# A change to a kernel

A Trainium2 kernel in raw Bass. Each change is traced through the code before it is run; then its result is given, and at the end why.

## The inputs

From the reference program:

~~~python
D_MODEL = 1024
BATCH = 1
SEQ = 512
DEPTH = 1
HG_HEADS = 8
HG_DK = 128
HG_DV = D_MODEL // HG_HEADS
HG_CHUNK = 64
RET_HEADS = 8
RET_DV = D_MODEL // RET_HEADS
RET_DK = RET_DV // 2
RET_CHUNK = 128
ROPE_BASE = 10000.0
EPS = 1e-6
HG_Q = HG_HEADS * HG_DK
HG_V = HG_HEADS * HG_DV
RET_Q = RET_HEADS * RET_DK
RET_V = RET_HEADS * RET_DV
SPLITS = [HG_Q, HG_Q, HG_V, HG_V, RET_Q, RET_Q, RET_V, RET_V, D_MODEL, D_MODEL]
D_IN = sum(SPLITS)
DEPTH_2 = 2
N_A_LAYERS = DEPTH_2 // 2
N_B_LAYERS = DEPTH_2 - N_A_LAYERS
CONV_WIDTH = 31
HEAD_DIM = 64
N_HEADS = D_MODEL // HEAD_DIM
N_KV_HEADS = N_HEADS // 4
GROUP = N_HEADS // N_KV_HEADS
WINDOW = 128
BLOCK = 128
N_BUCKETS = 32
MAX_DISTANCE = 128
D_FF = -(-8 * D_MODEL // (3 * 256)) * 256
NEG_INF = -1e30
_drawn_inputs = setup_inputs
def setup_inputs(seed=0):
    out = dict(first_inputs(seed))
    for name, value in second_inputs(seed + 1).items():
        if name != "x":
            out[name + "_2"] = value
    return out
def setup_inputs(seed=0):
    import zlib
    import numpy as np
    out = dict(_drawn_inputs(seed))
    spreads = {}
    factors = {'norm_g': 3.268,
     'b_ada': 3.12,
     'hg_lb_logits': 7.003,
     'hg_norm_g': 8.0,
     'ret_norm_g': 8.0,
     'conv_b_pw1_2': 3.627,
     'conv_ln_b_2': 3.868,
     'norm_kv_2': 4.274,
     'sinks_2': 8.0}
    for name, (base, spread) in spreads.items():
        noise = np.random.default_rng([zlib.crc32(name.encode()), seed]).standard_normal(out[name].shape)
        drawn = base * np.exp(spread * noise) if base else spread * noise
        out[name] = __import__('jax').numpy.asarray(drawn.astype(out[name].dtype))
    for name, factor in factors.items():
        out[name] = (out[name] * factor).astype(out[name].dtype)
    return out
~~~

## The kernel

This version passes the check below. Parts that the changes do not touch are left out, as marked.

~~~python
from contextlib import ExitStack
import numpy as np
import concourse.bass as bass
from concourse import mybir
F32 = mybir.dt.float32
F32R = mybir.dt.float32r
I32 = mybir.dt.int32
ACT = mybir.ActivationFunctionType
ALU = mybir.AluOpType
AX_X = mybir.AxisListType.X
P = 128
T = 512
D = 1024
KC = D // P
NT = T // P
# ... lines 16 to 23 left out
TAPS = 31
# ... lines 25 to 35 left out
FF_ORDER, FF_STARTS = ff_order()
FF_PAIRS = len(FF_ORDER)
FF_MIXES = sum(FF_PARTS[:MIXED_PARTS]) // 2
HALF = KC // 2
TH = T // 2
PAIRED = tuple(c + h * HALF for c in range(HALF) for h in range(2))
AH = 16
KVH = 4
HD = 64
BAND = 256
# ... lines 46 to 48 left out
DVE_CHUNKS = (0, 2, 3, 4)
POOL_CHUNK = 1
SHARED_CHUNK = 2
SHARED_AT = 29
PART_CHUNK = 4
PART_AT = 16
PE_FIRST = 4
PE_CONV = KC - PE_FIRST
POOL_TAPS_FROM = 6
POOL_TAPS = [(POOL_CHUNK, k) for k in range(TAPS)] + [(SHARED_CHUNK, k) for k in range(SHARED_AT, TAPS)]
TAP_BANKS = (0, 2, 3)
TAP_RUNS = (8, 10, 12, 12, 12, 12, 12)
def tap_schedule():
    stop = {c: {SHARED_CHUNK: SHARED_AT, PART_CHUNK: PART_AT}.get(c, TAPS) for c in DVE_CHUNKS}
    done, bank, last, order, runs, n = {c: 0 for c in DVE_CHUNKS}, {}, {}, [], [], 0
    free = list(TAP_BANKS)
    for upto in range(1, KC + 1):
        left = sum(stop[c] - done[c] for c in DVE_CHUNKS)
        run = []
        for _ in range(TAP_RUNS[upto - 1] if upto < KC else left):
            new = [c for c in DVE_CHUNKS if c < upto and c not in bank and c not in order]
# ... lines 70 to 78 left out
                free.append(bank.pop(c))
                order.append(c)
# ... lines 81 to 86 stand in the diff
SPREAD = (TAP_SETS - 1) * FOLD + T
FIRST_SETS = (PART_AT // FOLD,) + (0,) * (PE_CONV - 1)
# ... lines 89 to 107 left out
VEC = {}
# ... lines 109 to 113 left out
    VEC[_name] = _at
    _at += _n
VECS = _at
# ... lines 117 to 121 left out
class Steps:
    def __init__(self, eng, sem):
        self.eng, self.sem = eng, sem
# ... lines 125 to 130 left out
    def mark(self, ins):
        ins.then_inc(self.sem, 1)
        self.local += 1
        return self.local
    def wait(self, local=None):
        v = self.base + (self.local if local is None else local)
        self.eng.wait_ge(self.sem, v if self.i is None else self.i * self.per + v)
    def done(self, ins):
        self.mark(ins)
        self.wait()
def program(nc, weights, ada_in, xT, x_turned, vec_in, sinks_in, rel_in, ret_tab, lvl_in, eye_in, tri_in, hot_in, ident_in, taps_in,
            rel_scratch, glu_scratch, outT):
    ctx = ExitStack()
    with ctx:
        def sb(name, shape, dt=F32, where=ctx):
            return where.enter_context(nc.sbuf_tensor(name, shape, dt))
        def sem(name):
            return ctx.enter_context(nc.semaphore(name))
# ... lines 149 to 164 left out
        vec = sb("vec", [P, VECS])
        ones_r = sb("ones_r", [P, P], F32R)
        ones = ones_r[:].bitcast(F32)
        ident = sb("ident", [P, P])
        eps_col = sb("eps_col", [P, 1])
# ... lines 170 to 172 left out
        sq = sb("sq", [P, 2, T])
# ... lines 174 to 178 left out
        first = ExitStack()
# ... lines 180 to 218 left out
        first.close()
        second = ExitStack()
        sb("line_up", [P, XB_PAD], where=second)
# ... lines 222 to 227 stand in the diff
        conv_mem = ExitStack()
        packs = sb("packs", [P, PE_CONV, FOLD * TAP_SETS, GROUP], where=conv_mem)
        glu = sb("glu", [P, KC, GLU], where=conv_mem)
        tap_table = sb("tap_table", [P, PE_CONV * FOLD * TAP_SETS + GROUP], where=conv_mem)
        conv = sb("conv", [P, KC, T], where=conv_mem)
        fold = sb("fold", [P, P], where=conv_mem)
        early_mem = ExitStack()
        hot = sb("hot", [33, REACH + 1], where=early_mem)
        rel = sb("rel", [33, AH], where=early_mem)
# ... lines 237 to 242 stand in the diff
        sums = sb("sums", [P, 2, 2, 3, T], F32R, where=mix_mem)
        sum_hi, sum_lo = sums[:, :, 0], sums[:, :, 1]
        diff = sb("diff", [P, T], where=mix_mem)
        hid_top = sb("hid_top", [P, 4 * TH + 3 * 2 * TH], F32R, where=mix_mem)
        mix_mem.close()
        square_mem = ExitStack()
        sb("below_squares", [P, 3 * HALF * 2 * TH + 2 * 3 * T], where=square_mem)
        squares = sb("squares", [P, 6, T], where=square_mem)
        square_mem.close()
        attn_mem = ExitStack()
        bias = sb("bias", [P, AH, BAND], where=attn_mem)
# ... lines 254 to 268 left out
        gps = ctx.enter_context(nc.psum_tensor("gps", [P, SLOTS, T], F32))
        aps = ctx.enter_context(nc.psum_tensor("aps", [P, 4, T], F32))
# ... lines 271 to 281 left out
        product = sem("product")
        tap_added = sem("tap_added")
# ... lines 284 to 301 left out
        sq_ready = sem("sq_ready")
# ... lines 303 to 306 left out
        sum_done = sem("sum_done")
        rstd_ready = sem("rstd_ready")
# ... lines 309 to 334 left out
        glu_out = [sem(f"glu_out{m}") for m in range(PE_CONV)]
# ... lines 336 to 340 left out
        spread_in = [sem(f"spread_in{m}") for m in range(PE_CONV)]
        conv_full = sem("conv_full")
        conv_copied = sem("conv_copied")
# ... lines 344 to 350 stand in the diff
        part_added = sem("part_added")
        silu_done = sem("silu_done")
# ... lines 353 to 388 left out
        def vcol(name, c=0):
            return vec[:, VEC[name] + c:VEC[name] + c + 1]
        def vdyn(name, c):
            return vec[:, bass.ds(c + VEC[name], 1)]
# ... lines 393 to 401 left out
            size, h = P >> level, (P >> level) // 2
            return view(ap, h - 1, [[size, 2 * P // size], [2 * P + 1, 2], [0, h]])
# ... lines 404 to 409 stand in the diff
        rows_of = bass.AP(aps.ap().tensor, aps.ap().offset, [list(aps.ap().ap[0]), [T + P, NT], [1, P]])
        products = [hbuf[:, 0, :], hbuf[:, 1, :], hbuf[:, 2, :], sq[:, 0, :], sq[:, 1, :]]
# ... lines 412 to 414 left out
        EYE_BLOCK = P // 2
        RMS_MIX, RMS_FIRST, RMS_LN, RMS_FF0, RMS_ATTN, RMS_FF1, RMS_LAST = range(7)
# ... lines 417 to 423 stand in the diff
        LAST_ROWS = [(c, HALVES[0]) for c in range(KC - 2)] + [(c, slice(0, T)) for c in range(KC - 2, KC)] + [(c, HALVES[1]) for c in range(KC - 2)]
        LAST_BANKS = (gps[:, 3, 0:TH], gps[:, 0, TH:])
        X_MIX, X_CONV_IN, X_PW2, X_KV, X_Q = range(5)
        UP_SUM, UP_ROW, GATE_ROW = ((aps[:, 2, 0:TH], gps[:, 2, 0:TH]), (aps[:, 3, 0:TH], gps[:, 3, 0:TH]), (gps[:, 0, :], gps[:, 1, :]))
        UP_ROWS = (aps[:, 2:4, 0:TH], gps[:, 2:4, 0:TH])
        NORM_BANK = gps[:, 1, :]
        MIX_BANKS, BLOCK_BANKS = aps[:, 0:2, :], aps[:, 2:4, :]
        MIX_T2, MIX_T3, MIX_T1, MIX_T4 = (MIX_BANKS[:, n // 2, n % 2 * TH:(n % 2 + 1) * TH] for n in range(4))
        SQUARES = [sq[:, 0, :], sq[:, 1, :]] + [squares[:, n, :] for n in range(5)] + [hbuf[:, 0, :]]
        def staged(f):
            return gps[:, 0:2, :] if f % FF_PAIRS == 0 else aps[:, 0:2, :]
# ... lines 435 to 469 left out
        def _(sp):
# ... lines 471 to 485 left out
            sp.dma_start(sink[:], sinks_in.to_broadcast([P, AH])).then_inc(consts_in, 16)
# ... lines 487 to 532 left out
        def _(pool):
# ... lines 534 to 551 left out
            TT(lead_hi, mixed[:, 0, :], ones[:, 0:1].to_broadcast([P, T]), ALU.mult).then_inc(lead_high, 1)
# ... lines 553 to 560 left out
            def tap(i):
                c, k = POOL_TAPS[i]
                pool.wait_ge(product, i + 1)
                if i > 1:
                    pool.wait_ge(tap_added, i - 1)
                if c == SHARED_CHUNK and k == SHARED_AT:
                    pool.wait_ge(conv_done, TAPS_END.index(c) + 1)
                TT(conv[:, c, :], conv[:, c, :], products[(i - 1) % len(products)], ALU.add).then_inc(tap_added, 1)
            def taps(first, last):
                for i in range(max(first, 1), last):
                    tap(i)
            pool.wait_ge(both_ready, 1)
            for n in range(SLOTS, 2 * KC):
                w_low(START["pw1"] + n // SLOTS, n % SLOTS)
                if n >= POOL_TAPS_FROM:
                    taps(2 * (n - POOL_TAPS_FROM), 2 * (n - POOL_TAPS_FROM) + 2)
            at = 2 * (2 * KC - POOL_TAPS_FROM)
            taps(at, at + 3)
            w_low(START["pw2"], 0)
            taps(at + 3, at + 6)
            w_low(START["pw2"], 1)
            taps(at + 6, TAPS)
            total = hbuf[:, 3, :]
# ... lines 584 to 590 stand in the diff
            def lows(first, last):
                with pool.Fori(first, last) as i:
# ... lines 593 to 606 left out
            def add_squares(n, first, last):
                for m in range(first, last):
                    pool.wait_ge(sq_ready, KC * n + m + 1)
# ... lines 610 to 633 left out
        def _(act):
            own = Steps(act, act_own)
            def w_high(I, j):
                act.wait_ge(raw_in[j], I * 16 + 16)
                act.wait_ge(tile_done[j], I + 1)
                nc.scalar.copy(w_hi[:, j, :], w_raw[:, j, :]).then_inc(hi_ready[j], 1)
# ... lines 640 to 645 left out
            def tables():
                nc.scalar.preload_act_table_set(LN)
            def rms_square(n, c, src):
                if c >= 2:
                    act.wait_ge(sum_done, SUMS[n] - KC + c - 1)
                nc.scalar.activation(sq[:, c % 2, :], src, ACT.Square).then_inc(sq_ready, 1)
            def rms_finish(n, out=rstd, bank=aps[:, 0, :]):
                act.wait_ge(sum_done, SUMS[n])
                own.done(nc.scalar.activation(lnv[:], bank, ACT.Ln, bias=eps_col[:], scale=1.0 / D))
                nc.scalar.activation(out[:], lnv[:], ACT.Exp, scale=-0.5).then_inc(rstd_ready, 1)
            def gain_high(dst, c, gain):
                nc.scalar.mul(dst[:, c, :], res[:, c, :], gain(c)).then_inc(xh_ready, 1)
            act.dma_start(vec[:], vec_in).then_inc(vec_loaded, 16)
# ... lines 659 to 661 left out
            nc.scalar.activation(c_sigmoid[:], vec[:, VEC["c"]:VEC["c"] + KC], ACT.Sigmoid).then_inc(c_sig, 1)
            tables()
            for c in range(KC):
# ... lines 665 to 668 left out
                nc.scalar.activation(FIRST_SQUARES[c % len(FIRST_SQUARES)], x0[:, c, :], ACT.Square).then_inc(sq_ready, 1)
# ... lines 670 to 673 left out
            nc.scalar.activation(lbt[:, 2:4, :], lbt[:, 0:2, :], ACT.Exp).then_inc(lb_exp, 1)
            for c in range(KC):
                bank = shift_banks[c % len(shift_banks)]
                act.wait_ge(shift_parts, c + 1)
                nc.scalar.copy(shift_rows[:, c % 2, :], bank[:, 0:P]).then_inc(shift_copied, 1)
# ... lines 679 to 681 left out
                own.wait()
                nc.scalar.activation(xa_hi[:, c, :], hbuf[:, c % 4, :], ACT.Identity, bias=mod[:, c:c + 1]).then_inc(xh_ready, 1)
# ... lines 684 to 688 left out
            with act.Fori(0, PAIRS) as p:
# ... lines 690 to 697 left out
                def decays(e):
# ... lines 699 to 701 left out
                    nc.scalar.activation(hbuf[:, 1, :], cum[:, e, :], ACT.Exp).then_inc(decay_ready, 1)
                def keys_by_token(u, dst):
                    nc.scalar.copy(dst[:].rearrange("p n k -> p (n k)"), bank(u)[:, 0:3 * P]).then_inc(taken[u % 4], 1)
# ... lines 705 to 708 left out
                def head_rstd(e):
# ... lines 710 to 716 left out
                    for r, dst in enumerate((lnv, rstd)):
                        u = U_NORM[e][r]
                        act.wait_ge(taken[u % 4], p * USES[u % 4] + (u // 4 + 2))
                        nc.scalar.activation(dst[:], dst[:], ACT.Exp, scale=-0.5).then_inc(hnorm, 1)
# ... lines 721 to 724 left out
                for e in range(2):
                    nc.scalar.activation(sq[:, e, :], chunk(2 + e), ACT.Sigmoid).then_inc(q_sig, 1)
                tables()
                act.wait_ge(f_ready, p + 1)
                nc.scalar.activation(forget[:], forget[:], ACT.Ln).then_inc(logf_ready, 1)
# ... lines 730 to 746 left out
                for n in range(2):
# ... lines 748 to 751 left out
                    nc.scalar.copy(rqk[:, n, :], b).then_inc(evicted[2 + n], 1)
# ... lines 753 to 765 left out
                def gate_product(c, e, first):
                    b = chunk(c) if c < PAIR_CHUNKS - 1 else full(at(c), c % SLOTS)
                    if first:
# ... lines 769 to 771 left out
                        nc.scalar.activation(sq[:, e, :], b, ACT.Sigmoid).then_inc(gate_sig, 1)
                    else:
                        act.wait_ge(evicted[(c - 2) % SLOTS], at(c - 2) + 2)
                        nc.scalar.activation(sq[:, e, :], b, ACT.Sigmoid).then_inc(evicted[c % SLOTS], 1)
# ... lines 776 to 796 left out
            for c in range(KC):
                if c in (0, KC - 1):
                    act.wait_ge(mixed_ready, 2 * PAIRS + (0 if c == 0 else 1))
                nc.scalar.copy(xa_hi[:, c, :], mixed[:, c, :]).then_inc(m_hi, 1)
# ... lines 801 to 803 left out
            def residual(phase, n, gain=None, dst=None, double=None, first_ahead=0, chunks=KC):
                tables()
                for c in range(chunks):
# ... lines 807 to 816 left out
                    square.then_inc(sq_ready, 1)
            residual("w_out", RMS_FIRST, lambda c: conv_gain[:, c:c + 1], xb_hi, lambda c: vcol("final_g", c), first_ahead=1)
            ahead(START["pw1"], 0)
            act.wait_ge(sum_done, SUMS[RMS_FIRST])
            own.done(nc.scalar.activation(lnv[:], aps[:, 0, :], ACT.Ln, bias=eps_col[:], scale=1.0 / D))
            nc.scalar.activation(rstd[:], lnv[:], ACT.Exp, scale=-0.5)
            nc.scalar.activation(sq[:, 0, :], lnv[:], ACT.Exp, scale=-1.0).then_inc(rstd_ready, 1)
            act.wait_ge(double_ready, 1)
            act.wait_ge(rstd_ready, RMS_FIRST + 1)
            own.done(nc.scalar.activation(lnv[:], sq[:, 1, :], ACT.Ln, bias=eps_col[:], scale=1.0 / D))
            nc.scalar.activation(sq[:, 0, :], lnv[:], ACT.Exp, scale=-0.5).then_inc(second_ready, 1)
            act.wait_ge(rel_copied, 2)
            act.dma_start(rel_scratch, rel_rows[:, None, :].to_broadcast([AH, P, REACH + 1])).then_inc(rel_out, 16)
            def tap_products(first, last):
                for i in range(max(first, 0), max(last, 0)):
                    c, k = POOL_TAPS[i]
                    src, w = glu[:, c, k:k + T], vcol("w_dw", c + k * KC)
# ... lines 834 to 845 stand in the diff
                    ahead(I, j)
                ahead(I, j + 1)
                tap_products(4 * c + 6 - 2 * POOL_TAPS_FROM, 4 * c + 8 - 2 * POOL_TAPS_FROM)
                act.wait_ge(evicted[j + 1], I + 2)
                nc.scalar.activation(conv[:, c, :], conv[:, c, :], ACT.Sigmoid, bias=vcol("b_pw1", c + KC)).then_inc(sig_ready, 1)
                tap_products(4 * c + 8 - 2 * POOL_TAPS_FROM, 4 * c + 10 - 2 * POOL_TAPS_FROM)
            for j in range(SLOTS):
                act.wait_ge(evicted[j], START["pw2"] + 1)
# ... lines 854 to 874 stand in the diff
                nc.scalar.activation(conv[:, c, :], hbuf[:, c % 4, :], ACT.Silu, bias=vcol("ln_b", c)).then_inc(silu_done, 1)
            raw, high = [blocks_of(w_raw, s) for s in range(2)], [blocks_of(w_hi, s, sum_hi) for s in range(2)]
            def first_row_high(I, s):
                act.wait_ge(raw_in[2 * s], I * 16 + 16)
                act.wait_ge(tile_done[2 * s], I + 1)
                nc.scalar.copy(w_hi[:, 2 * s, :], w_raw[:, 2 * s, :]).then_inc(hi_ready[2 * s], 1)
            def last_block_high(I, s):
                act.wait_ge(raw_in[2 * s + 1], I * 16 + 16)
                act.wait_ge(tile_done[2 * s + 1], I + 1)
                nc.scalar.copy(high[s]["w22"], raw[s]["w22"]).then_inc(hi_ready[2 * s + 1], 1)
            def sums_high(I, f, s):
                act.wait_ge(tile_done[2 * s + 1], I + 1)
                act.wait_ge(sum_made, 3 * f + 2)
                nc.scalar.copy(sum_hi[:, s, 0:2, :], staged(f)).then_inc(sum_high, 1)
            def last_sum_high(f, s):
                act.wait_ge(sum_made, 3 * f + 3)
                nc.scalar.copy(high[s]["sum4"], staged(f)[:, 0, :]).then_inc(sum_high, 1)
            def diff_to_high(I, f, s):
                act.wait_ge(diff_made, f + 1)
                act.wait_ge(tile_done[2 * s + 1], I + 1)
                nc.scalar.copy(high[s]["diff"], diff[:]).then_inc(diff_high, 1)
            def copied(f, step, dst, src):
                act.wait_ge(product_done, 4 * f + step)
                nc.scalar.copy(dst, src).then_inc(partial_copied, 1)
            def residual_mix(layer, phase, n, x_mix, first_ahead=0):
                gain = lambda c: vcol("norm_ffn", layer * KC + PAIRED[c])
                up, f0 = START[f"up{layer}"], layer * FF_PAIRS
                def scale(c):
# ... lines 903 to 918 left out
                def mixes_high(m):
                    act.wait_ge(mix_made, HALF * layer + m + 1)
                    nc.scalar.copy(x_mix[:, :, m, 0, :], MIX_BANKS.rearrange("p a (b t) -> p (a b) t", t=TH)).then_inc(mix_high, 1)
                def square(c):
                    nc.scalar.activation(SQUARES[c], res[:, PAIRED[c], :], ACT.Square).then_inc(sq_ready, 1)
# ... lines 924 to 967 left out
                for n in range(2):
                    nc.scalar.copy(x_mix[:, 2 * n:2 * n + 2, HALF - 1, 0, :], halves(MIX_BANKS[:, n, :])).then_inc(mix_high, 1)
                square(7)
            residual_mix(0, "pw2", RMS_FF0, xb_mix, first_ahead=1)
            def ffn(layer, hidden, norm, n_next, gain=None, dst=None):
                f0, up, down = layer * FF_PAIRS, START[f"up{layer}"], START[f"down{layer}"]
                def silu(I, s):
                    act.wait_ge(evicted[s], I + 2)
                    nc.scalar.activation(sq[:, s, :], sq[:, s, :], ACT.Silu).then_inc(silu_ready, 1)
                def row_copy(s, part, k):
# ... lines 978 to 980 left out
                    nc.scalar.copy(halves(hbuf[:, 0, :]), UP_ROWS[s]).then_inc(row_copied, 1)
                def hidden_high(s, part, k):
# ... lines 983 to 985 left out
                    elif part >= MIXED_PARTS:
                        nc.scalar.copy(halves(hidden[:, k, :]), UP_ROWS[s]).then_inc(hid_high, 1)
                    elif k % 2 == 1:
                        nc.scalar.copy(hid_double(k // 2)[:, :, 0, :], UP_ROWS[s]).then_inc(hid_high, 1)
# ... lines 990 to 1051 left out
                if layer == 0:
# ... lines 1053 to 1055 left out
                    act.dma_start(bias[:], band).then_inc(bias_in, 16)
# ... lines 1057 to 1063 left out
            act.wait_ge(sum_done, SUMS[RMS_ATTN])
# ... lines 1065 to 1082 left out
            def attention_high(c):
                act.wait_ge(o_full, c + 1)
                nc.scalar.copy(xb_hi[:, c, :], gps[:, c % SLOTS, :]).then_inc(o_hi, 1)
            def attention_exp(c):
                for e in range(2):
                    hh = 2 * c + e
                    for n in range(NT):
                        s = scores[:, e, n, P if n == 0 else 0:BAND]
                        act.wait_ge(min_ready, NT * hh + n + 1)
                        nc.scalar.activation(s, s, ACT.Exp, bias=row_min[:, e, n:n + 1], scale=-1.0,
                                             accum_out=row_sum[:, e, n:n + 1])
# ... lines 1094 to 1108 left out
            for h, cols in enumerate(HALVES):
                act.wait_ge(half_added, h + 1)
                nc.scalar.activation(sq[:, 1, cols], res[:, KC - 1, cols], ACT.Square).then_inc(sq_ready, 1)
                act.wait_ge(sum_done, SUMS[RMS_LAST] + h)
                own.done(nc.scalar.activation(lnv[:, cols], aps[:, h, cols], ACT.Ln, bias=eps_col[:], scale=1.0 / D))
                nc.scalar.activation(rstd[:, cols], lnv[:, cols], ACT.Exp, scale=-0.5).then_inc(rstd_ready, 1)
        @block.vector
        def _(dve):
            own = Steps(dve, dve_own)
            TT, TS, STT = nc.vector.tensor_tensor, nc.vector.tensor_scalar, nc.vector.scalar_tensor_tensor
            silu_c = mixed[:, KC - 2:, :].rearrange("p k t -> p (k t)")
            def full(I, j):
                dve.wait_ge(tile_done[j], I + 2)
                return gps[:, j, :]
            for j in range(SLOTS):
                dve.sem_inc(evicted[j], 1)
                dve.sem_inc(taken[j], 1)
            dve.sem_inc(gates_used, 1)
# ... lines 1127 to 1138 stand in the diff
                        h(c + 3)
            def gain_low(b, c, gain, hi, lo):
                dve.wait_ge(xh_ready, KC * b + c + 1)
                STT(lo[:, c, :], res[:, c, :], gain(c), hi[:, c, :].bitcast(F32), ALU.mult, ALU.subtract).then_inc(x_ready, 1)
            own.done(nc.vector.memset(lnv[:, 0:P], 1.0))
            TT(ones_r[:], lnv[:, 0:P], lnv[:, 0:P], ALU.mult)
            nc.vector.memset(eps_col[:], EPS).then_inc(made, 1)
# ... lines 1146 to 1149 left out
            l0, l1 = (vec[:, VEC[n]:VEC[n] + KC] for n in ("lb0", "lb1"))
# ... lines 1151 to 1159 left out
            for m in range(1, KC - 1):
                dve.wait_ge(sq_ready, m + 1)
# ... lines 1162 to 1173 left out
            def scaled_input(c):
                if c == 0:
                    dve.wait_ge(mix_added, KC - 2)
                    dve.wait_ge(rstd_ready, RMS_MIX + 1)
                if c >= 4:
                    dve.wait_ge(x_ready, c - 3)
                own.wait(gain_at[c])
                STT(hbuf[:, c % 4, :], x0[:, c, :], mix_gain[:, c:c + 1], rstd[:], ALU.mult, ALU.mult).then_inc(h_ready, 1)
# ... lines 1182 to 1199 left out
            with dve.Fori(0, PAIRS) as p:
# ... lines 1201 to 1277 left out
                def normalize(e, r, dst):
                    u = U_AV[e][r]
                    dve.wait_ge(hnorm, p * 4 + (2 * e + r + 1))
                    TT(dst, aps[:, u % 4, :], (lnv, rstd)[r][:], ALU.mult).then_inc(taken[u % 4], 1)
# ... lines 1282 to 1286 left out
                def branch_gate(c, e, r):
                    was_evicted(c)
                    was_evicted(c - 2)
                    TT(gates[:, 2 * r + e, :], gates[:, 2 * r + e, :], sq[:, e, :], ALU.mult).then_inc(gates_used, 1)
# ... lines 1291 to 1294 left out
                own.wait()
                own.done(TS(key[:], forget[:], -1.0, 1.0, ALU.mult, ALU.add))
                TS(forget[:], forget[:], TINY, None, ALU.max).then_inc(f_ready, 1)
                for e in range(2):
                    dve.wait_ge(q_sig, p * 2 + (e + 1))
                    TT(q[:, e, :], gps[:, 2 + e, :], sq[:, e, :], ALU.mult).then_inc(evicted[2 + e], 1)
# ... lines 1301 to 1307 left out
                own.wait()
                def branch_column(e):
                    c = GATE_CHUNKS[e]
                    dve.wait_ge(raw_in[c % SLOTS], at(c) * 16 + 16)
                    own.done(nc.vector.tensor_tensor_reduce(
                        hbuf[:, 2:4, :].rearrange("p e t -> p (e t)"), w_raw[:, c % SLOTS, :], silu_c, op0=ALU.mult, op1=ALU.add,
                        scale=1.0, scalar=0.0, accum_out=gate_sum[:, e:e + 1]))
# ... lines 1315 to 1378 left out
                TT(xa_lo[:, c, :], mixed[:, c, :], xa_hi[:, c, :].bitcast(F32), ALU.subtract).then_inc(m_lo, 1)
            nc.vector.memset(rel[32:33, :], NEG).then_inc(rel_copied, 1)
# ... lines 1381 to 1386 stand in the diff
            for m in range(PE_CONV):
                TT(packs[:, m], tap_table[:, m * n:(m + 1) * n, None].to_broadcast([P, n, GROUP]), mask, ALU.mult)\
# ... lines 1389 to 1395 left out
            def residual(phase, n, scale=None, shift=None, build=None, double=False):
                def add_squares(m):
                    dve.wait_ge(sq_ready, KC * n + m + 1)
# ... lines 1399 to 1410 left out
                for c in range(KC):
# ... lines 1412 to 1418 left out
                    if scale is not None:
                        ins = STT(res[:, c, :], b, scale(c), res[:, c, :], ALU.mult, ALU.add)
                    elif shift is not None:
                        ins = STT(res[:, c, :], b, shift(c), res[:, c, :], ALU.add, ALU.add)
# ... lines 1423 to 1429 left out
                    gain_low(build[0], KC - 1, *build[1:])
            residual("w_out", RMS_FIRST, scale=lambda c: mod[:, 2 * KC + c:2 * KC + c + 1],
# ... lines 1432 to 1437 stand in the diff
            TT(lnv[:], rstd[:], sq[:, 0, :], ALU.mult).then_inc(both_ready, 1)
            dve.wait_ge(sq_ready, KC * RMS_FIRST + KC)
            def normed_residual(c):
                STT(res[:, c, :], res[:, c, :], vcol("final_g", c), rstd[:], ALU.mult, ALU.mult).then_inc(res_ready, 1)
            made_at = {}
            def taps(plan):
                for c, k, b, last in plan:
                    src, w, bank = glu[:, c, k:k + T], vcol("w_dw", c + k * KC), aps[:, b, :]
                    if k == 0:
                        dve.wait_ge(evicted[2 * (c % 2)], START["pw1"] + c // 2 + 2)
# ... lines 1448 to 1454 stand in the diff
                            made_at[c] = own.mark(STT(bank, src, w, bank, ALU.mult, ALU.add))
                        else:
                            STT(conv[:, c, :], src, w, bank, ALU.mult, ALU.add).then_inc(conv_done, 1)
            bank_of = {c: b for run in TAP_PLAN for c, _, b, _ in run}
            def halves_in(c):
                I, j = START["pw1"] + c // 2, 2 * (c % 2)
                TT(conv[:, c, :], full(I, j + 1), lnv[:], ALU.mult).then_inc(evicted[j + 1], 1)
                own.mark(TT(gps[:, j, :], full(I, j), lnv[:], ALU.mult))
                return I, j
            def gate(c, I, j, scaled_at):
                dve.wait_ge(sig_ready, c + 1)
# ... lines 1466 to 1471 stand in the diff
                I, j = halves_in(c)
                scaled_at = own.local
# ... lines 1474 to 1492 stand in the diff
            last_high = [blocks_of(w_hi, s, sum_hi)["sum4"] for s in range(2)]
            first_sum, second_sum = (lambda f: staged(f)[:, 0, :]), (lambda f: staged(f)[:, 1, :])
# ... lines 1495 to 1511 left out
            def residual_mix(layer, phase, n, x_mix, shift=None):
# ... lines 1513 to 1546 left out
                def mix(m):
                    c = 2 * m + 1
                    evicted_before(c)
                    own.wait(made[m])
                    at = own.mark(STT(MIX_T2, second(c), gain(c), MIX_T1, ALU.mult, ALU.subtract))
                    STT(MIX_T3, second(c), gain(c), block_bank(c - 1)[:, TH:], ALU.mult, ALU.subtract)
                    own.wait(at)
                    STT(MIX_T4, first(c), gain(c), MIX_T2, ALU.mult, ALU.subtract).then_inc(mix_made, 1)
# ... lines 1555 to 1699 left out
            def attention_min(c):
                for e in range(2):
                    hh = 2 * c + e
                    dve.wait_ge(s_full, hh + 1)
                    for n in range(NT):
                        k = slice(P if n == 0 else 0, BAND)
                        o = (n % 2) * BAND
                        nc.vector.tensor_tensor_reduce(
                            scores[:, e, n, k], aps[:, 2 * e + n // 2, o + k.start:o + k.stop], bias[:, hh, k],
                            op0=ALU.add, op1=ALU.min, scale=1.0, scalar=sink_neg[:, hh:hh + 1],
                            accum_out=row_min[:, e, n:n + 1]).then_inc(min_ready, 1)
# ... lines 1711 to 1744 left out
        def _(pe):
# ... lines 1746 to 2033 left out
            dense(START["w_out"], 2, xa, part=(1, KC))
            layer("w_out", xa, first=3)
# ... lines 2036 to 2041 stand in the diff
                    mm(gps[:, SLOTS - 1, 0:n], xb_hi[:, 0, 0:P], xb_hi[:, 0, 0:n], start=True, stop=True)
            def column_sums(out, src, first, last):
                for g in range(NT):
                    ins = mm(out[g * GROUP:(g + 1) * GROUP, 0:P], ones[:, 0:GROUP], src[:, g * P:(g + 1) * P], start=first, stop=last)
                return ins
            def to_rows(src):
                for g in range(NT):
                    rows = slice(g * GROUP, (g + 1) * GROUP)
                    ins = mm(aps[:, g, g * P:(g + 1) * P], fold[rows, :], src[rows, :], start=True, stop=True)
                return ins
            def add_to_mean(src, first=False, last=False):
                return column_sums(aps[:, 1, :], src, first, last)
            def packed_taps(m):
# ... lines 2055 to 2057 left out
                for q in range(FIRST_SETS[m], TAP_SETS):
                    for g in range(FOLD):
                        last = mm(gps[g * GROUP:(g + 1) * GROUP, m, :], packs[:, m, g * TAP_SETS + q, :],
                                  spreads[m][:, g, q * FOLD:q * FOLD + T], start=q == FIRST_SETS[m], stop=q == TAP_SETS - 1)
                last.then_inc(conv_full, 1)
            for m in range(PE_CONV):
                packed_taps(m)
                if m == 2:
                    pe.wait_ge(conv_sum, 1)
# ... lines 2067 to 2094 stand in the diff
            dense_abreast(START["pw2"], xa, lambda k: pe.wait_ge(xh_ready, KC * X_PW2 + k + 1), x_wait(X_PW2))
            layer("pw2", xa, first=SLOTS)
            highs, lows = [blocks_of(w_hi, s, sum_hi) for s in range(2)], [blocks_of(w_lo, s, sum_lo) for s in range(2)]
# ... lines 2098 to 2108 left out
            def seven_products(f, I, s, x, lead=None, mixes=None):
# ... lines 2110 to 2116 left out
                def product(name, out, start=False, k0=0, k1=HALF):
# ... lines 2118 to 2135 left out
                product("w11", UP_ROW[s], start=True).then_inc(product_done, 1)
# ... lines 2137 to 2145 left out
                if in_turn:
                    product("diff", UP_SUM[s], start=True, k0=split).then_inc(product_done, 1)
# ... lines 2148 to 2150 left out
                product("w12", GATE_ROW[s][:, 0:TH]).then_inc(tile_done[2 * s], 1)
                pe.wait_ge(partial_copied, 4 * f + 3)
                product("sum1", UP_ROW[s]).then_inc(product_done, 1)
# ... lines 2154 to 2157 left out
                product("sum4", GATE_ROW[s][:, TH:]).then_inc(tile_done[2 * s + 1], 1)
            def ffn(layer_n, norm, x_mix, hidden):
# ... lines 2160 to 2170 left out
                for part in range(MIXED_PARTS):
                    lead_down, last_down = (FF_ORDER.index(("down", part, m)) for m in (0, KC // 2 - 1))
                    quads(at, lead_down // 2)
                    for n in range(lead_down // 2 * 2, last_down // 2 * 2 + 2):
                        if n == lead_down:
                            pe.wait_ge(hid_low, mixed_at(layer_n, part + 1, 0))
                        kind, _, _ = FF_ORDER[n]
# ... lines 2178 to 2182 left out
                ready_k = lambda k: pe.wait_ge(rows_free, f0 + FF_ORDER.index(("up", MIXED_PARTS, k)) + 3)
# ... lines 2184 to 2343 left out
def tap_sets(w_dw):
    taps = np.zeros((FOLD * TAP_SETS, D), np.float32)
    taps[:TAPS] = w_dw
    taps = taps[:, PE_FIRST * P:].reshape(TAP_SETS, FOLD, PE_CONV, FOLD, GROUP)
# ... lines 2348 to 2390 left out
def kernel(**inputs):
# ... lines 2392 to 2415 left out
    aps = {k: nc.dram_tensor(f"{k}_dram", v.shape, mybir.dt.from_np(v.dtype), kind="ExternalInput").ap()
# ... lines 2417 to 2423 left out
~~~

## The check

Each version is built for the chip and then run in the instruction-level simulator with its race detector on. The run must end, and the outputs must be finite and agree with the reference within bounds. A version can fail by a data race, a semaphore race, a deadlock, NaN or inf, wrong values, a read of memory that it has not written, or a refusal by the build. The simulator fills memory that was never written with NaN and refuses most reads of bytes that still belong to an earlier tile.

## Change 1, to the kernel above

~~~diff
--- before.py
+++ after.py
@@ -81,6 +81,8 @@
         runs.append(run)
     return runs, order
 TAP_PLAN, TAPS_END = tap_schedule()
+LN_SQUARES = (PE_FIRST + 1, DVE_CHUNKS[0], POOL_CHUNK, PART_CHUNK, PE_FIRST + 2, SHARED_CHUNK, TAPS_END[-1], KC - 1)
+LN_POOLED = 5
 FOLD = 4
 TAP_SETS = -(-TAPS // FOLD)
 GROUP = P // FOLD
@@ -222,6 +224,10 @@
         xb_mem = ExitStack()
         xb_mix = sb("xb_mix", [P, 4, HALF, 2, TH], F32R, where=xb_mem)
         xb_mem.close()
+        ln_mem = ExitStack()
+        sb("below_ln_squares", [P, KC * T], where=ln_mem)
+        ln_squares = sb("ln_squares", [P, KC, T], where=ln_mem)
+        ln_mem.close()
         xb_hi = sb("xb_hi", [P, KC, T], F32R, where=second)
         xb_lo = sb("xb_lo", [P, KC, T], F32R, where=second)
         res = sb("res", [P, KC, T], where=second)
@@ -237,6 +243,8 @@
         rel_rows = sb("rel_rows", [AH, REACH + 1], where=early_mem)
         early_mem.close()
         spread_part = sb("spread_part", [P, FOLD, SPREAD], where=conv_mem)
+        dw_bias = sb("dw_bias", [P, KC], where=conv_mem)
+        dw_mean = sb("dw_mean", [P, 2], where=conv_mem)
         conv_mem.close()
         mix_mem = ExitStack()
         x_blocks = sb("x_blocks", [P, 3, HALF, 2, TH], F32R, where=mix_mem)
@@ -344,7 +352,12 @@
         conv_done = sem("conv_done")
         conv_sum = sem("conv_sum")
         mean_done = sem("mean_done")
-        center_done = sem("center_done")
+        bias_parts = sem("bias_parts")
+        bias_ready = sem("bias_ready")
+        squares_added = sem("squares_added")
+        mean_square = sem("mean_square")
+        mean_copied = sem("mean_copied")
+        var_ready = sem("var_ready")
         mean_small = sem("mean_small")
         mean_rows = sem("mean_rows")
         rstd_small = sem("rstd_small")
@@ -404,6 +417,7 @@
         def close(ap, level):
             return ap.rearrange("p (n e h) -> p n e h", e=2, h=(P >> level) // 2)
         spreads = [spread_part] + [spread[:, m] for m in range(PE_CONV - 1)]
+        mean_wide, square_total = sq[:, 0, :], sq[:, 1, :]
         def by_tile(t):
             return t.rearrange("p (g t) -> p g t", t=P)
         small = by_tile(lnv)
@@ -417,7 +431,7 @@
         SUMS = {}
         USED = {}
         for n in range(7):
-            SUMS[n] = SUMS.get(n - 1, 0) + (KC if n == RMS_LN else 1)
+            SUMS[n] = SUMS.get(n - 1, 0) + 1
             USED[n] = USED.get(n - 1, 0) + (KC - 2 if n - 1 in (RMS_FIRST, RMS_FF0, RMS_ATTN, RMS_FF1) else 0)
         FIRST_SQUARES = [sq[:, 0, :], sq[:, 1, :]] + [hbuf[:, n, :] for n in range(4)]
         HALVES = (slice(0, TH), slice(TH, T))
@@ -584,7 +598,16 @@
             pool.wait_ge(tap_added, TAPS - 1)
             pool.wait_ge(conv_done, TAPS_END.index(DVE_CHUNKS[0]) + 1)
             TT(total, conv[:, DVE_CHUNKS[0], :], conv[:, POOL_CHUNK, :], ALU.add).then_inc(conv_sum, 1)
+            def add_ln_squares(first, last):
+                for n in range(first, last):
+                    pool.wait_ge(sq_ready, KC * RMS_LN + n + 1)
+                    if n > 1:
+                        pool.wait_ge(squares_added, n - 1)
+                    TT(square_total, ln_squares[:, LN_SQUARES[0], :] if n == 1 else square_total, ln_squares[:, LN_SQUARES[n], :], ALU.add)\
+                        .then_inc(squares_added, 1)
             taps(TAPS, len(POOL_TAPS))
+            pool.wait_ge(tap_added, len(POOL_TAPS) - 1)
+            add_ln_squares(1, LN_POOLED)
             w_low(START["pw2"], 2)
             w_low(START["pw2"], 3)
             pool.sem_inc(diff_low, 1)
@@ -834,12 +857,13 @@
                     if k == 0 or k == SHARED_AT and c == SHARED_CHUNK:
                         act.wait_ge(evicted[2 * (c % 2)], START["pw1"] + c // 2 + 2)
                     if k == 0:
-                        nc.scalar.activation(conv[:, c, :], src, ACT.Identity, bias=vcol("b_dw", c), scale=w).then_inc(product, 1)
+                        nc.scalar.activation(conv[:, c, :], src, ACT.Identity, bias=dw_bias[:, c:c + 1], scale=w).then_inc(product, 1)
                     else:
                         if i > len(products):
                             act.wait_ge(tap_added, i - len(products))
                         nc.scalar.mul(products[(i - 1) % len(products)], src, w).then_inc(product, 1)
             nc.scalar.preload_act_table(ACT.Sigmoid)
+            act.wait_ge(bias_ready, 1)
             for c in range(KC):
                 I, j = START["pw1"] + c // 2, 2 * (c % 2)
                 if c > 0:
@@ -854,21 +878,41 @@
             ahead(START["pw2"], 0)
             def conv_out(m):
                 act.wait_ge(conv_full, m + 1)
-                nc.scalar.activation(conv[:, PE_FIRST + m, :], gps[:, m, :], ACT.Identity, bias=vcol("b_dw", PE_FIRST + m))\
+                nc.scalar.activation(conv[:, PE_FIRST + m, :], gps[:, m, :], ACT.Identity, bias=dw_bias[:, PE_FIRST + m:PE_FIRST + m + 1])\
                   .then_inc(conv_copied, 1)
             at = 4 * KC + 6 - 2 * POOL_TAPS_FROM
             tap_products(at, len(POOL_TAPS))
-            for m in range(1, PE_CONV):
-                conv_out(m)
+            def ln_square(c):
+                nc.scalar.activation(ln_squares[:, c, :], conv[:, c, :], ACT.Square).then_inc(sq_ready, 1)
+            tables()
+            conv_out(1)
+            act.wait_ge(conv_copied, 1)
+            ln_square(PE_FIRST + 1)
+            act.wait_ge(conv_done, TAPS_END.index(DVE_CHUNKS[0]) + 1)
+            ln_square(DVE_CHUNKS[0])
+            act.wait_ge(tap_added, TAPS - 1)
+            ln_square(POOL_CHUNK)
+            act.wait_ge(part_added, 1)
+            ln_square(PART_CHUNK)
+            conv_out(2)
+            act.wait_ge(conv_copied, 2)
+            ln_square(PE_FIRST + 2)
+            act.wait_ge(tap_added, len(POOL_TAPS) - 1)
+            ln_square(SHARED_CHUNK)
+            act.wait_ge(conv_done, len(TAPS_END))
+            ln_square(TAPS_END[-1])
+            conv_out(3)
+            act.wait_ge(conv_copied, 3)
+            ln_square(KC - 1)
             act.wait_ge(mean_done, 1)
             nc.scalar.mul(small[:, 0, :], aps[:, 1, 0:P], -1.0 / D).then_inc(mean_small, 1)
-            tables()
-            for c in range(KC):
-                act.wait_ge(center_done, c + 1)
-                rms_square(RMS_LN, c, conv[:, c, :])
-            act.wait_ge(sum_done, SUMS[RMS_LN])
-            own.done(nc.scalar.activation(small[:, 1, :], gps[:, 0, 0:P], ACT.Ln, bias=eps_col[:], scale=1.0 / D))
-            nc.scalar.activation(small[:, 2, :], small[:, 1, :], ACT.Exp, scale=-0.5).then_inc(rstd_small, 1)
+            act.wait_ge(mean_small, 1)
+            nc.scalar.activation(small[:, 3, :], small[:, 0, :], ACT.Square).then_inc(mean_square, 1)
+            act.wait_ge(mean_rows, 1)
+            nc.scalar.copy(by_tile(mean_wide), rows_of).then_inc(mean_copied, 1)
+            act.wait_ge(var_ready, 2)
+            own.done(nc.scalar.activation(small[:, 2, :], small[:, 1, :], ACT.Ln, bias=eps_col[:]))
+            nc.scalar.activation(small[:, 2, :], small[:, 2, :], ACT.Exp, scale=-0.5).then_inc(rstd_small, 1)
             for c in range(KC):
                 act.wait_ge(h_ready, KC + c + 1)
                 nc.scalar.activation(xa_hi[:, c, :], hbuf[:, c % 4, :], ACT.Silu, bias=vcol("ln_b", c)).then_inc(xh_ready, 1)
@@ -1127,12 +1171,22 @@
             dve.sem_inc(mixed_ready, 1)
             dve.sem_inc(rows_free, 2)
             def x_build(src, gain, hi, lo):
-                dve.wait_ge(rstd_ready, RMS_LN + 1)
+                centred = {}
+                def center(c):
+                    centred[c] = own.mark(TT(src[:, c, :], src[:, c, :], mean_wide, ALU.add))
                 def h(c):
+                    own.wait(centred[c])
                     STT(by_tile(hbuf[:, c % 4, :]), by_tile(src[:, c, :]), gain(c), rows_of, ALU.mult, ALU.mult).then_inc(h_ready, 1)
                 for c in range(3):
-                    h(c)
+                    center(c)
+                dve.wait_ge(rstd_ready, RMS_LN + 1)
+                h(0)
+                h(1)
+                center(3)
+                h(2)
                 for c in range(KC):
+                    if c + 4 < KC:
+                        center(c + 4)
                     dve.wait_ge(silu_done, c + 1)
                     TT(lo[:, c, :], src[:, c, :], hi[:, c, :].bitcast(F32), ALU.subtract).then_inc(x_ready, 1)
                     if c + 3 < KC:
@@ -1381,6 +1435,7 @@
             nc.vector.memset(glu[:, :, 0:PAD], 0.0)
             nc.vector.memset(glu[:, :, PAD + T:], 0.0)
             nc.vector.memset(fold[:], 1.0 / GROUP)
+            nc.vector.memset(dw_bias[:], 1.0 / D)
             dve.wait_ge(taps_loaded, 16)
             n = FOLD * TAP_SETS
             mask = tap_table[:, None, PE_CONV * n:].to_broadcast([P, n, GROUP])
@@ -1432,6 +1487,11 @@
                      build=(X_CONV_IN, lambda c: conv_gain[:, c:c + 1], xb_hi, xb_lo), double=True)
             dve.wait_ge(rel_full, 1)
             TS(rel_rows[:], aps[0:AH, 3, 0:REACH + 1], -1.0, None, ALU.mult).then_inc(rel_copied, 1)
+            dve.wait_ge(bias_parts, 1)
+            own.done(nc.vector.tensor_tensor_reduce(
+                dw_bias[:], aps[:, 2, 0:KC], dw_bias[:], op0=ALU.mult, op1=ALU.add, scale=1.0, scalar=0.0,
+                accum_out=dw_mean[:, 0:1]))
+            TT(dw_bias[:], vec[:, VEC["b_dw"]:VEC["b_dw"] + KC], dw_mean[:, 0:1].to_broadcast([P, KC]), ALU.subtract).then_inc(bias_ready, 1)
             dve.wait_ge(rstd_ready, RMS_FIRST + 1)
             TT(sq[:, 1, :], aps[:, 1, :], sq[:, 0, :], ALU.mult).then_inc(double_ready, 1)
             dve.wait_ge(second_ready, 1)
@@ -1448,7 +1508,7 @@
                         before = [n for n, d in enumerate(TAPS_END) if bank_of[d] == b and n < TAPS_END.index(c)]
                         if before:
                             dve.wait_ge(conv_done, before[-1] + 1)
-                        made_at[c] = own.mark(TS(bank, src, w, vcol("b_dw", c), ALU.mult, ALU.add))
+                        made_at[c] = own.mark(TS(bank, src, w, dw_bias[:, c:c + 1], ALU.mult, ALU.add))
                     else:
                         own.wait(made_at[c])
                         if not last:
@@ -1466,6 +1526,7 @@
                 own.wait(scaled_at)
                 STT(glu[:, c, PAD:PAD + T], gps[:, j, :], vcol("b_pw1", c), conv[:, c, :], ALU.add, ALU.mult).then_inc(evicted[j], 1)
             dve.wait_ge(both_ready, 1)
+            dve.wait_ge(bias_ready, 1)
             for c in range(KC):
                 if c > 0:
                     taps(TAP_PLAN[c - 1][:-2])
@@ -1474,19 +1535,21 @@
                 if c > 0:
                     taps(TAP_PLAN[c - 1][-2:])
                 gate(c, I, j, scaled_at)
-            taps(TAP_PLAN[KC - 1])
+            part_end = [n for n, (c, _, _, last) in enumerate(TAP_PLAN[KC - 1]) if c == PART_CHUNK and last][0] + 2
+            taps(TAP_PLAN[KC - 1][:part_end])
             dve.wait_ge(conv_done, TAPS_END.index(PART_CHUNK) + 1)
             dve.wait_ge(conv_full, 1)
             TT(conv[:, PART_CHUNK, :], gps[:, 0, :], conv[:, PART_CHUNK, :], ALU.add).then_inc(part_added, 1)
-            dve.wait_ge(mean_rows, 1)
-            for c in range(KC):
-                TT(by_tile(conv[:, c, :]), rows_of, by_tile(conv[:, c, :]), ALU.add).then_inc(center_done, 1)
-            for c in range(KC // 2):
-                normed_residual(c)
-            dve.wait_ge(center_done, KC)
+            taps(TAP_PLAN[KC - 1][part_end:])
+            dve.wait_ge(mean_square, 1)
+            dve.wait_ge(sum_done, SUMS[RMS_LN])
+            STT(small[:, 1, :], gps[:, 1, 0:P], 1.0 / D, small[:, 3, :], ALU.mult, ALU.subtract).then_inc(var_ready, 1)
+            dve.wait_ge(var_ready, 1)
+            TS(small[:, 1, :], small[:, 1, :], 0.0, None, ALU.max).then_inc(var_ready, 1)
+            dve.wait_ge(mean_copied, 1)
             dve.wait_ge(x_ready, KC * X_PW2)
             x_build(conv, lambda c: vcol("ln_g", c), xa_hi, xa_lo)
-            for c in range(KC // 2, KC):
+            for c in range(KC):
                 normed_residual(c)
             raw = [blocks_of(w_raw, s) for s in range(2)]
             last_low = [blocks_of(w_lo, s, sum_lo)["sum4"] for s in range(2)]
@@ -2036,6 +2099,7 @@
             pe.wait_ge(hot_in_sem, 32)
             pe.wait_ge(rel_copied, 1)
             mm(aps[0:AH, 3, 0:REACH + 1], rel[:], hot[:], start=True, stop=True).then_inc(rel_full, 1)
+            mm(aps[:, 2, 0:KC], ones[:], vec[:, VEC["b_dw"]:VEC["b_dw"] + KC], start=True, stop=True).then_inc(bias_parts, 1)
             layer_then("pw1", KC // 2, xb, x_wait(X_CONV_IN), lambda: sum_running(RMS_FIRST, double=True))
             def keep_busy(passes, n=T):
                 for _ in range(passes):
@@ -2067,28 +2131,30 @@
                     add_to_mean(hbuf[:, 3, :], first=True)
                     pe.wait_ge(conv_copied, 1)
                     add_to_mean(conv[:, PE_FIRST + 1, :])
+            def add_to_squares(src, first=False, last=False):
+                return column_sums(gps[:, 1, :], src, first, last)
             pe.wait_ge(conv_copied, 2)
             add_to_mean(conv[:, PE_FIRST + 2, :])
-            pe.wait_ge(conv_copied, PE_CONV - 1)
-            add_to_mean(conv[:, KC - 1, :])
             pe.wait_ge(tap_added, len(POOL_TAPS) - 1)
             add_to_mean(conv[:, SHARED_CHUNK, :])
-            for c in TAPS_END:
-                if c not in (DVE_CHUNKS[0], SHARED_CHUNK, PART_CHUNK):
-                    pe.wait_ge(conv_done, TAPS_END.index(c) + 1)
-                    add_to_mean(conv[:, c, :])
             pe.wait_ge(part_added, 1)
-            add_to_mean(conv[:, PART_CHUNK, :], last=True).then_inc(mean_done, 1)
-            keep_busy(2)
+            add_to_mean(conv[:, PART_CHUNK, :])
+            pe.wait_ge(squares_added, LN_POOLED - 1)
+            add_to_squares(square_total, first=True)
+            pe.wait_ge(sq_ready, KC * RMS_LN + LN_POOLED + 1)
+            add_to_squares(ln_squares[:, SHARED_CHUNK, :])
+            pe.wait_ge(conv_done, len(TAPS_END))
+            add_to_mean(conv[:, TAPS_END[-1], :])
+            pe.wait_ge(sq_ready, KC * RMS_LN + LN_POOLED + 2)
+            add_to_squares(ln_squares[:, TAPS_END[-1], :])
+            pe.wait_ge(conv_copied, PE_CONV - 1)
+            add_to_mean(conv[:, KC - 1, :], last=True).then_inc(mean_done, 1)
+            pe.wait_ge(sq_ready, KC * RMS_LN + KC)
+            add_to_squares(ln_squares[:, KC - 1, :], last=True).then_inc(sum_done, 1)
             pe.wait_ge(mean_small, 1)
             to_rows(small[:, 0, :]).then_inc(mean_rows, 1)
-            keep_busy(4)
-            for c in range(KC):
-                if c > 0:
-                    keep_busy(1, P)
-                pe.wait_ge(sq_ready, KC * RMS_LN + c + 1)
-                column_sums(gps[:, 0, :], sq[:, c % 2, :], c == 0, c == KC - 1).then_inc(sum_done, 1)
-            keep_busy(4)
+            keep_busy(6)
+            pe.wait_ge(mean_copied, 1)
             pe.wait_ge(rstd_small, 1)
             to_rows(small[:, 2, :]).then_inc(rstd_ready, 1)
             keep_busy(6)
~~~

### Trace

1. Hunks in order.
 - `LN_SQUARES`, `LN_POOLED` = 5.
 - `ln_squares` [P, 8, 512] over the second half of the `xb_hi`/`xb_lo` space.
 - `dw_bias`, `dw_mean` after `spread_part`.
 - Six semaphores replace `center_done`.
 - `mean_wide` = `sq[:, 0]`, `square_total` = `sq[:, 1]`.
 - `SUMS[RMS_LN]` grows by 1, not 8.
 - Pool sums five squares before `w_low(pw2, 2)`.
 - ACT takes the bias from `dw_bias`, writes squares, copies the mean and makes rstd.
 - `x_build` centres in place.
 - DVE sets and builds `dw_bias`, splits the last taps and computes the variance; `normed_residual` moves wholly after `x_build`.
 - PE adds a bias sum in `aps[:, 2, 0:8]` and sums squares in `gps[:, 1]`.

2. Space. `below_ln_squares` is 4096 floats, the size of `xb_hi`, so `ln_squares` is exactly `xb_lo`. Does anything still read `xb_lo`? `keep_busy` reads only `xb_hi[:, 0]`. The first `ln_square` follows `conv_full >= 2`, issued by PE after pw1, and matmuls complete in order. `spread_part` is 4*540 = 2160 floats. The early buffers beneath are 2*(REACH+1)+16, with REACH+1 at most 512 because it is written in one bank; at most 1040. So `dw_bias` lies above them. Growth is 40 bytes.

3. Bias. PE issues `mm(aps[:, 2, 0:KC], ones[:], vec...)` after `rel_copied >= 1`. DVE had read `vec` and made `ones` by then. Each output column is one chunk's sum over partitions. DVE multiplies by 1/1024 and accumulates over 8 columns, giving the mean of `b_dw`. It has one PSUM input, in-place at equal positions. `own.done` guards `dw_mean` and the rewrite of `dw_bias`. Subtracting one constant from all channels leaves layer norm unchanged.

4. Is the memset of `dw_bias` finished before the reduce reads it? It is several DVE instructions ahead, and residual("w_out") writes `res`, ACT reads it, and `gain_low` waits on `xh_ready`; that chain returns to DVE from instructions later than the memset. Closed by `dve.wait_ge(xh_ready, KC * b + c + 1)`.

5. Bank 2 afterwards: tap banks are 0, 2, 3, and the first TS on bank 2 is behind `own.done`. ACT readers of `dw_bias` are behind `act.wait_ge(bias_ready, 1)`. DVE adds `dve.wait_ge(bias_ready, 1)`. No cycle: PE's sum is before pw1, and DVE raises `bias_ready` before it needs `rstd_ready`. Earlier users of bank 2 are in omitted lines; the adjoining write to bank 3 relies on the same `rel_copied`.

6. Counts on `sq_ready`, base KC*2 = 16. ACT order is 5, 0, 1, 4, 6, 2, TAPS_END[-1], 7, equal to `LN_SQUARES`. Pool n=1 waits 18 and adds chunks 5 and 0; n=4 waits 21 and adds chunk 6. `squares_added` reaches 4, PE's `LN_POOLED - 1`. PE then waits 22, 23, 24 for chunks 2, TAPS_END[-1], 7. Each square is counted once if TAPS_END[-1] is 3.

7. Is it 3? Stops total 31+29+31+16 = 107; the first seven runs take 78, leaving 29. Three banks mean that chunk 4 starts only when another finishes. The choice rule is in omitted lines. The `[0] + 2` slice needs chunk 4 to end in the last run. This fits a plan ending with 3, but the printed lines do not settle it.

8. Source waits. Chunk 5 follows `conv_copied` 1, chunk 0 its `conv_done`, chunk 1 `tap_added` 30, chunk 4 `part_added`, chunk 2 `tap_added` 32, chunk 7 `conv_copied` 3. `POOL_TAPS` has 33 entries and tap 0 has no add, so 32 is reachable.

9. Does `square_total` clobber a live product? `products` include `sq[:, 0]` and `sq[:, 1]`. Pool waits for 32 added taps first, and ACT has issued all products. `mean_wide` is written after PE's `mean_rows`, itself after the same wait.

10. PSUM. Mean sums are in `aps[:, 1]`, squares in `gps[:, 1]`: separate banks, so no start flag clears the other. `gps[:, 1]` was read by `conv_out(1)`; PE waits `conv_copied` 2 first. `to_rows` writes banks 0..3 of `aps`; PE has waited `conv_done` for all four chunks and `mean_small` for bank 1. `keep_busy(6)` writes `gps[:, 3]`, after `conv_copied` 3. The second `to_rows` must come after ACT's copy of `rows_of`, and `pe.wait_ge(mean_copied, 1)` stands before it. The Trainium skill's PSUM page makes two engines on one bank and quadrant an error; each pair here is ordered.

11. Mean list: `total` (0+1), 5, 6, 2, 4, TAPS_END[-1], 7, with start on the first and stop on 7. Removed loop over `TAPS_END` gave chunk 3; same set under the condition of step 7.

12. Variance: `small[:, 0]` = -mean, `small[:, 3]` = its square, behind `mean_small`. DVE waits `mean_square` and `sum_done`, takes gps/1024 minus the square, waits `var_ready` 1, clamps to 2. ACT waits 2, Ln with eps, `own.done`, Exp in place. The four slots of `lnv` do not collide. `lnv`'s last DVE readers precede the final taps. Cancellation is mild since the common bias is removed.

13. `x_build`. Centres 0, 1, 2, then h(0), h(1), centre 3, h(2); trip 0 centres 4 and runs h(3); trip 3 centres 7; trip 4 runs h(7). Each h waits `centred[c]`. Centring overwrites `conv`: readers of the finished chunks were ACT squares, PE sums and Pool's `total`, all before `mean_rows`, hence before DVE's `mean_copied`. `hbuf` reuse still waits `silu_done`. `sq` is next written by residual_mix after ACT has waited for every `h_ready`, thus after all centring.

14. Removed waits: the eight `center_done` waits and square sums go together. `SUMS` matches the single `sum_done`. `rstd_ready` still reaches 3. `normed_residual` still gives eight increments; chunks 4 to 7 already ran there. How residual_mix waits is omitted.

15. Deadlock. Pool now waits, before `w_low(pw2, 2)`, for conv_out(1), conv_out(2) and `part_added`. These need PE convolution and DVE taps, neither of which needs that low tile in the printed lines. PE at m == 2 needs `conv_sum`, which Pool gives earlier. ACT's final order depends on `conv_full` 4, reached without later ACT work. SP's queue order is omitted.

16. Forecast: no fault found. The riskiest access is ACT's multi-bank read of the mean rows beside the next `to_rows`, closed by `pe.wait_ge(mean_copied, 1)`. Residual doubt sits in the tap order and SP's queue. A pass is expected.

Verdict before the run: it passes the check (chance of passing: 82 in 100).

### Result

The version passed the check. It also gave the right result on a Trainium2 chip.

## Why change 1 passed

A near version failed with a data race:

~~~text
PsumBankConflict: PSUM bank conflict (core 0): PE WRITE(aps) and the earlier Activation READ(aps) both use PSUM bank 5, partitions 0-31, and nothing orders them: the earlier instruction is Activation instruction #446 and engine PE is only synchronized with Activation instructions through #445.
Prior Instruction I-2247 : ACT Activation out=[dt.float32@lnv_set+384:[[512, 128], [1, 128]]] in=[dt.float32@aps_set+512:[[2048, 128], [1, 128]], 0, 0.0009765625, 0] func=ActivationFunctionType.Square  update:S[mean_square]++1
[cut]
~~~

From that version to this one:

~~~diff
--- before.py
+++ after.py
@@ -907,5 +907,6 @@
             act.wait_ge(mean_done, 1)
             nc.scalar.mul(small[:, 0, :], aps[:, 1, 0:P], -1.0 / D).then_inc(mean_small, 1)
-            nc.scalar.activation(small[:, 3, :], aps[:, 1, 0:P], ACT.Square, scale=1.0 / D).then_inc(mean_square, 1)
+            act.wait_ge(mean_small, 1)
+            nc.scalar.activation(small[:, 3, :], small[:, 0, :], ACT.Square).then_inc(mean_square, 1)
             act.wait_ge(mean_rows, 1)
             nc.scalar.copy(by_tile(mean_wide), rows_of).then_inc(mean_copied, 1)
~~~

The bank at issue is `aps[:, 1, :]`, where the mean's column sums land. PE waits only `pe.wait_ge(mean_small, 1)` before `to_rows(small[:, 0, :])`. Its g = 1 matmul writes that same bank again.

In the near version, ACT read the bank once more after the `nc.scalar.mul` that raises `mean_small`. The line was `nc.scalar.activation(small[:, 3, :], aps[:, 1, 0:P], ACT.Square, scale=1.0 / D)`. The message names this pair's reader: a Square into `lnv_set+384`, updating `mean_square`, as Activation instruction #446, while PE is synchronized only through #445. The PE writer is likely the g = 1 matmul of `to_rows`, since the message gives only "PE WRITE(aps)". Bank 5 fits `aps[:, 1]` if `gps` holds the first four banks.

Here the square reads `small[:, 0, :]` in SBUF, so `mul` is ACT's last read of the bank before `to_rows`, and `mean_small` covers it. The new `act.wait_ge(mean_small, 1)` orders the square behind the write of `small[:, 0, :]`.

The deciding rule is from the message and the Trainium skill's PSUM page: a TensorE write and a ScalarE read of one bank and quadrant must be ordered. ACT's later read through `rows_of` is covered by `pe.wait_ge(mean_copied, 1)`.

The trace in hindsight. The forecast was right. Step 10 decided it with "`mean_small` for bank 1", and step 12 noted that the square stands "behind `mean_small`". Neither said that the square must read SBUF for that wait to suffice. Step 16 named the later `rows_of` read as riskiest; that line does guard a real hazard, but not the one the near version hit.

Step 14 is false in "the eight `center_done` waits": nine go, eight in ACT's loop and DVE's `dve.wait_ge(center_done, KC)`.

Steps 7, 14 and 15 rested in part on left-out lines: the tap order, the waits of `residual_mix`, and SP's queue. The pass settles that these raise no failure in the check; correct values fit `TAPS_END[-1]` being 3. The chip result was right as well.

To carry over. When a change adds a consumer of a PSUM result, check that the next matmul on that bank is ordered behind the last read of that bank, for example by a wait for a semaphore raised by that read or by a later compute instruction of the same engine, not only by an earlier one; a further consumer can read the SBUF copy behind its own wait.
